# A change to a kernel

A Trainium2 kernel in raw Bass. Each change is traced through the code before it is run; then its result is given, and at the end why.

## The inputs

From the reference program:

~~~python
D_MODEL = 2048
BATCH = 1
SEQ = 256
DEPTH = 1
DEC_BATCH = 8
DEC_SEQ = 8
PAST_LEN = 256
PAGE_SIZE = 128
HEAD_DIM = 128
NSA_HEADS = 8
NSA_KV_HEADS = 2
NSA_GROUP = NSA_HEADS // NSA_KV_HEADS
CMP_LEN = 32
CMP_STRIDE = 16
SEL_BLOCK = 64
SEL_TOP_N = 16
WINDOW = 512
FORCE_BONUS = 1.0e4
MOBA_HEADS = 4
MOBA_BLOCK = 256
MOBA_TOP_K = 3
MEM_HEADS = 4
N_MEM = 256
NSA_Q_BLOCK = 64
MOBA_Q_BLOCK = 32
NSA_WIDTH = NSA_HEADS * HEAD_DIM
NSA_KV_WIDTH = NSA_KV_HEADS * HEAD_DIM
MOBA_WIDTH = MOBA_HEADS * HEAD_DIM
MEM_WIDTH = MEM_HEADS * HEAD_DIM
N_BRANCH = 3
IN_SPLITS = (NSA_WIDTH, 2 * NSA_KV_WIDTH, 2 * NSA_KV_WIDTH, 2 * NSA_KV_WIDTH, 3 * NSA_HEADS, NSA_WIDTH,
             MOBA_WIDTH, 2 * MOBA_WIDTH, MOBA_WIDTH, MEM_WIDTH, MEM_WIDTH, N_BRANCH * D_MODEL)
IN_WIDTH = sum(IN_SPLITS)
RMS_EPS = 1e-6
NEG_INF = -1e30
kernel_name = 'hybrid_nsa_moba_memory_step'
_drawn_inputs = setup_inputs
def setup_inputs(seed: int = 0) -> dict:
    key = jax.random.key(seed)
    ks = jax.random.split(key, 24)
    f32 = jnp.float32
    n_pages = PAST_LEN // PAGE_SIZE
    n_pool = (5 * DEC_BATCH * n_pages + 3) // 4
    win_rows = min(WINDOW, PAST_LEN)
    def nrm(k, shape, scale):
        return jax.random.normal(k, shape, f32) * scale
    page_table = jax.random.permutation(ks[0], n_pool)[:DEC_BATCH * n_pages].reshape(DEC_BATCH, n_pages).astype(jnp.int32)
    return {
        'x_prompt': nrm(ks[1], (BATCH, SEQ, D_MODEL), 1.0),
        'x_sample': nrm(ks[2], (DEC_BATCH, DEC_SEQ, D_MODEL), 1.0),
        'cache_cmp_kv': nrm(ks[3], (DEPTH, n_pool, PAGE_SIZE, 2, NSA_KV_HEADS, HEAD_DIM), 1.0),
        'cache_sel_kv': nrm(ks[4], (DEPTH, n_pool, PAGE_SIZE, 2, NSA_KV_HEADS, HEAD_DIM), 1.0),
        'cache_moba_kv': nrm(ks[5], (DEPTH, n_pool, PAGE_SIZE, 2, MOBA_HEADS, HEAD_DIM), 1.0),
        'cache_win_kv': nrm(ks[6], (DEPTH, DEC_BATCH, win_rows, 2, NSA_KV_HEADS, HEAD_DIM), 1.0),
        'cache_mem_kv': nrm(ks[7], (DEPTH, DEC_BATCH, N_MEM, 2, MEM_HEADS, HEAD_DIM), 1.0),
        'page_table': page_table,
        'mem_prompt': nrm(ks[8], (BATCH, N_MEM, D_MODEL), 1.0),
        'norm_g': 1.0 + nrm(ks[9], (DEPTH, D_MODEL), 0.1),
        'w_in': nrm(ks[10], (DEPTH, D_MODEL, IN_WIDTH), D_MODEL ** -0.5),
        'phi_pos': nrm(ks[11], (DEPTH, 2, CMP_LEN, HEAD_DIM), 0.1),
        'phi_w1': nrm(ks[12], (DEPTH, 2, CMP_LEN, HEAD_DIM, HEAD_DIM), (CMP_LEN * HEAD_DIM) ** -0.5),
        'phi_w2': nrm(ks[13], (DEPTH, 2, HEAD_DIM, HEAD_DIM), HEAD_DIM ** -0.5),
        'mem_norm_g': 1.0 + nrm(ks[14], (DEPTH, D_MODEL), 0.1),
        'w_mem_kv': nrm(ks[15], (DEPTH, D_MODEL, 2 * MEM_WIDTH), D_MODEL ** -0.5),
        'w_br_nsa': nrm(ks[16], (DEPTH, NSA_WIDTH, D_MODEL), NSA_WIDTH ** -0.5),
        'w_br_moba': nrm(ks[17], (DEPTH, MOBA_WIDTH, D_MODEL), MOBA_WIDTH ** -0.5),
        'w_br_mem': nrm(ks[18], (DEPTH, MEM_WIDTH, D_MODEL), MEM_WIDTH ** -0.5),
        'w_out': nrm(ks[19], (DEPTH, D_MODEL, D_MODEL), D_MODEL ** -0.5),
        'final_norm_g': 1.0 + nrm(ks[20], (D_MODEL,), 0.1),
    }
def setup_inputs(seed=0):
    import zlib
    import numpy as np
    out = dict(_drawn_inputs(seed))
    spreads = {}
    factors = {'phi_pos': 5.805}
    for name, (base, spread) in spreads.items():
        noise = np.random.default_rng([zlib.crc32(name.encode()), seed]).standard_normal(out[name].shape)
        drawn = base * np.exp(spread * noise) if base else spread * noise
        out[name] = jnp.asarray(drawn.astype(out[name].dtype))
    for name, factor in factors.items():
        out[name] = (out[name] * factor).astype(out[name].dtype)
    return out
~~~

## The kernel

This version passes the check below. Parts that the changes do not touch are left out, as marked.

~~~python
import numpy as np
import concourse.bass as bass
from concourse import mybir
from contextlib import ExitStack
P = 128
D_MODEL, SEQ, DEC_BATCH, DEC_SEQ, PAST, PAGE = 2048, 256, 8, 8, 256, 128
HD, NSA_H, GROUPS, MOBA_H, MEM_H, N_MEM = 128, 8, 2, 4, 4, 256
REP = NSA_H // GROUPS
CMP_LEN, CMP_STRIDE = 32, 16
N_CMP = SEQ // CMP_STRIDE - 1
EPS = 1e-6
NEG = -1e30
KB = D_MODEL // P
N_SMP = DEC_BATCH * DEC_SEQ
TOK = SEQ + N_SMP
HEADS = NSA_H + MOBA_H + MEM_H
PAGES = PAST // PAGE
KEYS_S = PAST + DEC_SEQ
SEQS = DEC_BATCH + 1
# ... lines 20 to 23 left out
J_K, J_MEM, J_CMP, J_Q, J_PHI, J_V, J_Z, J_G0, J_MRG, J_OUT, J_END = 0, 4, 8, 10, 16, 20, 24, 32, 40, 64, 72
NGP = 32
# ... lines 26 to 31 left out
class Chain:
# ... lines 33 to 40 left out
    def add(self, ins):
# ... lines 42 to 46 left out
    def link(self, ins):
        self.wait(self.add(ins))
    def settle(self):
        self.n, self.at = self.n + self.at, 0
def build(nc, A):
    ctx = ExitStack()
    with ctx:
# ... lines 54 to 63 left out
        def fixed(name, shape, dt=f32):
            t = at(name, shape, dt, top[0])
            top[0] += -(-4 * int(np.prod(shape[1:])) // 32) * 32
            return t
        raw = fixed("raw", [P, 2, KB, P])
        w_hi = fixed("w_hi", [P, 2, KB, P], f32r)
        w_lo = fixed("w_lo", [P, 2, KB, P], f32r)
        h_hi = fixed("h_hi", [P, KB, TOK], f32r)
        h_lo = fixed("h_lo", [P, KB, TOK], f32r)
        ident = fixed("ident", [P, P])
# ... lines 74 to 76 left out
        dist = fixed("dist", [P, 2 * SEQ])
        mask_cmp = fixed("mask_cmp", [P, 2, CMP_STRIDE])
# ... lines 79 to 91 left out
        kc = fixed("kc", [P, SEQS * GROUPS, N_CMP])
# ... lines 93 to 95 left out
        Z_, O_, Q_, K_, V_, G_ = F, F + 20480, F + 40960, F + 61440, F + 81920, F + 94208
# ... lines 97 to 105 left out
        q_t = at("q_t", [P, HEADS, TOK], f32, Q_)
        kv_t = at("kv_t", [P, 16, TOK], f32, K_)
# ... lines 108 to 117 left out
        o_t = at("o_t", [P, HEADS, TOK], f32, O_)
# ... lines 119 to 124 left out
        p_sel = fixed("p_sel", [P, 384])
# ... lines 126 to 130 left out
        pt_x = fixed("pt_x", [P, 2, SEQ])
        vc_g = fixed("vc_g", [P, P])
        z_tmp = fixed("z_tmp", [P, TOK])
        p_c = at("p_c", [P, 2, P], f32, Z_ + 15 * 4 * TOK)
# ... lines 135 to 138 left out
        o_rows = fixed("o_rows", [P, 3, P])
# ... lines 140 to 144 left out
        vs_sel = fixed("vs_sel", [P, 2, 2 * P])
        vs_win = fixed("vs_win", [P, 2, 2 * P])
        vs_moba = fixed("vs_moba", [P, 2, 4 * P])
        vs_mem = fixed("vs_mem", [P, 2, 4 * P])
        assert top[0] <= G_
        top[0] = G_
# ... lines 151 to 158 stand in the diff
        vs_new = fixed("vs_new", [P, 8 * P])
        ptb = [fixed(f"ptb{n}", [P, 3, P]) for n in range(2)]
        top[0] = used_up
        oz = fixed("oz", [P, 2, TOK])
        g12 = fixed("g12", [P, 2, 2, TOK])
        assert top[0] <= F
# ... lines 165 to 173 left out
        bank = [ctx.enter_context(nc.psum_tensor(f"bank{n}", [P, 512], f32)) for n in range(8)]
        W, (S0, S1, S2, P0, P1, OB) = bank[:2], bank[2:]
# ... lines 176 to 179 left out
        raw_ready, hi_ready, lo_ready, mm_done, w_free = [two(n) for n in ("raw_ready", "hi_ready", "lo_ready", "mm_done", "w_free")]
# ... lines 181 to 183 left out
        v_hi_rdy, v_lo_rdy = sem("v_hi_rdy"), sem("v_lo_rdy")
        (gains_in, ones_rdy, wg0_rdy, hi1_rdy, lo1_rdy, x_squared, m_squared, x_summed, m_summed, ss_done, rms_v, rms_r, hi_x, lo_x, hi_m, lo_m, gn_in, gn_rdy, gn_done, gn_copied,
         consts_in, g_turned, g_tanh, g_rows, pages_in, cmp_in, pos_in, own_cmp, hid_x, hid_e, hid_rdy, kc_done,
         kc_rdy, v_turned, v_rows_rdy, kv_out, gate_wr, gate_rd, vnew_wr, win_wr) = [sem(n) for n in (
# ... lines 188 to 190 left out
        (s_ready, vc_rdy, max_rdy, exp_done, p_ready, pt_ready, pt_copied, o_ready, o_copied, z_rdy, z_tanh, z_done, g0_rdy,
         smp_saved, pt_win_copied) = [sem(n) for n in ("s_ready vc_rdy max_rdy exp_done p_ready pt_ready pt_copied o_ready "
# ... lines 193 to 205 left out
        def cross_rows(i, q):
            flat = p_x[:].rearrange("p q n -> p (q n)")
# ... lines 208 to 211 left out
        def _(sp):
# ... lines 213 to 237 left out
            sp.wait_ge(mm_done[0], 2)
# ... lines 239 to 244 left out
            for u in range(2):
                sp.wait_ge(mm_done[u], J_MEM + 5)
# ... lines 247 to 253 left out
            sp.wait_ge(lo_ready[1], J_V + 1)
            for n in range(4):
                sp.dma_start(raw[:, 1, 4 * n:4 * n + 4, :].rearrange("p k c -> p (k c)"),
                             A["stream"][2 * J_V + 1, :, 4 * n * P:(4 * n + 4) * P]).then_inc(v_raw_in[n], 16)
# ... lines 258 to 269 left out
            def load_values(b):
# ... lines 271 to 276 left out
                sp.dma_start(vs_new[0:DEC_SEQ, :], vnew_dram[b * DEC_SEQ:(b + 1) * DEC_SEQ, :]).then_inc(vs_in, 16)
            for i in range(NSA_H):
                weight_tile(1, J_Z + i + 1)
                if i == NSA_H - 1:
                    sp.wait_ge(o_ready, NSA_H)
# ... lines 282 to 285 left out
                if i == NSA_H - 2:
                    sp.wait_ge(s_ready, 3 * NSA_H)
                    sp.wait_ge(kv_out, 32)
                    sp.wait_ge(smp_saved, 2)
# ... lines 290 to 310 left out
        def _(pool):
# ... lines 312 to 315 left out
            pool.wait_ge(mm_done[1], 4)
            pool.dma_start(pages[:], A["page_table"]).then_inc(pages_in, 16)
            for dst, name in ((w_phi2, "phi_w2"), (dist, "dist"), (mask_cmp, "mask_cmp"),
                              (vis_cmp, "vis_cmp"), (slopes, "slopes"), (ident, "ident")):
                pool.dma_start(dst[:], A[name]).then_inc(consts_in, 16)
# ... lines 321 to 324 left out
            for k in range(3):
                for h in range(NSA_H):
                    if k == 0:
                        dst = gate_smpc[h * DEC_SEQ:(h + 1) * DEC_SEQ, :]
                    else:
                        r0 = (k - 1) * 64 + h * DEC_SEQ
                        dst = gate_smp[r0:r0 + DEC_SEQ, :]
                    with nc.allow_non_contiguous_dma(reason="few gates"):
                        pool.dma_start(dst, src[k, h]).then_inc(gate_rd, 16)
            for u in range(2):
                pool.wait_ge(mm_done[u], J_MEM + 5)
            pool.dma_start(cmp_t[:, :, 2 * SEQS, :], A["phi_pos"]).then_inc(pos_in, 16)
            for u in range(2):
                pool.wait_ge(w_free[u], J_CMP + 2 + 1)
            pool.dma_start(A["mem_out"][0:4].rearrange("t p c -> p t c"), kv_t[:, 12:16, 0:N_MEM]).then_inc(kv_out, 16)
            pool.dma_start(A["kv_out"][0:12].rearrange("t p c -> p t c"), kv_t[:, 0:12, :]).then_inc(kv_out, 16)
            for u in range(2):
                pool.wait_ge(w_free[u], J_V + 1)
            nc.gpsimd.tensor_copy(q_smp[:].rearrange("p b h t -> p h b t"), q_t[:, :, SEQ:TOK].rearrange("p h (b t) -> p h b t", t=DEC_SEQ)).then_inc(smp_saved, 1)
            nc.gpsimd.tensor_copy(k_smp[:], kv_t[:, 4:12, SEQ:TOK]).then_inc(smp_saved, 1)
# ... lines 345 to 351 stand in the diff
            pool.wait_ge(s_ready, 3 * NSA_H)
            for b in range(DEC_BATCH):
                if b:
                    pool.wait_ge(bs_ready, 3 * b)
                cols = slice(b * DEC_SEQ, (b + 1) * DEC_SEQ)
                nc.gpsimd.tensor_copy(kt_nsa[:, :, PAST:KEYS_S], k_smp[:, 0:4, cols]).then_inc(b_staged, 1)
                nc.gpsimd.tensor_copy(kt_moba[:, :, PAST:KEYS_S], k_smp[:, 4:8, cols]).then_inc(b_staged, 1)
                nc.gpsimd.tensor_copy(qb_pad[:, :, 0:DEC_SEQ], q_smp[:, b, NSA_H:HEADS, :]).then_inc(b_staged, 1)
                if b == 0:
                    pool.wait_ge(o_ready, NSA_H)
                    nc.gpsimd.memset(vs_new[:], 0.0).then_inc(new_zero, 1)
            for n in range(DEC_BATCH):
                pool.wait_ge(mm_done[1], J_MRG + 2 * n + 2)
                pool.dma_start(A["win_old"][n], A["cache_win"][n]).then_inc(win_wr, 16)
            for u in range(2):
                pool.wait_ge(mm_done[u], J_OUT + 1)
# ... lines 368 to 370 left out
            with pool.Fori(0, KB // 2 - 1) as k:
                for u in range(2):
                    pool.wait_ge(w_free[u], k + (J_OUT + 2))
                    nc.gpsimd.tensor_tensor(y_sq[:, u, :], one(y_t, k * 2 + u), one(y_t, k * 2 + u), ALU.mult).then_inc(y_sums, 1)
                    pool.wait_ge(y_sums, k * 4 + (2 * u + 2))
                    nc.gpsimd.tensor_tensor(y_ss[:], y_ss[:], y_sq[:, u, :], ALU.add).then_inc(y_sums, 1)
            pool.wait_ge(w_free[0], J_END + 1)
            nc.gpsimd.tensor_tensor(y_sq[:, 0, :], y_t[:, KB - 2, :], y_t[:, KB - 2, :], ALU.mult).then_inc(y_sums, 1)
            pool.wait_ge(y_sums, 2 * KB - 2)
            nc.gpsimd.tensor_tensor(y_ss[:], y_ss[:], y_sq[:, 0, :], ALU.add).then_inc(y_sums, 1)
            pool.wait_ge(win_wr, 16 * DEC_BATCH)
            pool.wait_ge(kv_out, 32)
# ... lines 383 to 385 left out
        def _(act):
            def split_hi(u, j):
                act.wait_ge(raw_ready[u], j * 16 + 16)
                act.wait_ge(mm_done[u], j + 1)
                nc.scalar.activation(w_hi[:, u], raw[:, u], ACT.Copy).then_inc(hi_ready[u], 1)
# ... lines 391 to 396 left out
            def high_part(hi, x, gain, n, done):
                for kb in range(4 * n, 4 * n + 4):
                    nc.scalar.activation(hi[:, kb, :], x[:, kb, :], ACT.Identity, scale=gains[:, gain, kb:kb + 1]).then_inc(done, 1)
# ... lines 400 to 407 left out
            for n in range(4):
                act.wait_ge(raw1_in[n], 16)
                nc.scalar.activation(w_hi[:, 1, 4 * n:4 * n + 4], raw[:, 1, 4 * n:4 * n + 4], ACT.Copy).then_inc(hi1_rdy, 1)
# ... lines 411 to 438 left out
            def turned_v(u, n, idx, m, new):
# ... lines 440 to 444 left out
                nc.scalar.activation(v_rows[:, :, bass.ds(idx * P, P)],
                                     tb[:, 0:256].rearrange("p (n d) -> p n d", n=2), ACT.Copy).then_inc(v_rows_rdy, 1)
                if new is None:
                    act.dma_start(A["mem_out"][bass.ds(m + 4, 1)].rearrange("a p c -> p (a c)"), v_tmp[:, u, 0:N_MEM]).then_inc(v_out[u], 16)
                else:
                    act.dma_start(A["kv_out"][bass.ds(m + 12, 1)].rearrange("a p c -> p (a c)"), v_tmp[:, u, :]).then_inc(v_out[u], 16)
# ... lines 451 to 470 left out
            act.wait_ge(mm_done[1], J_V + 1)
            for n in range(4):
                act.wait_ge(v_raw_in[n], 16)
                nc.scalar.activation(w_hi[:, 1, 4 * n:4 * n + 4], raw[:, 1, 4 * n:4 * n + 4], ACT.Copy).then_inc(v_hi_rdy, 1)
            act.sem_inc(hi_ready[1], 1)
            def value_pair(k):
                for u in range(2):
                    split_hi(u, k + (J_V + 1))
                for u in range(2):
                    turned_v(u, k * 2 + (4 + u), k * 2 + u, k * 2 + u, k * 2 + u)
# ... lines 481 to 497 left out
            def sample_exps(b):
# ... lines 499 to 505 left out
                nc.scalar.activation(pb_mem[:], S2[:, 0:N_MEM], ACT.Exp, bias=nmx[:, 3:4], accum_out=sums[:, 3:4]).then_inc(bexp_done, 1)
# ... lines 507 to 516 left out
            for i in range(NSA_H):
                act.wait_ge(pt_ready, i * 3 + 2)
                nc.scalar.activation(pt_ab[:, 1, :], P1[:], ACT.Copy).then_inc(pt_win_copied, 1)
                z_tanh_tile(0, i)
                act.wait_ge(o_ready, i + 1)
                nc.scalar.activation(o_t[:, i, 0:SEQ], OB[:, 0:SEQ], ACT.Copy)
                nc.scalar.activation(o_t[:, i + NSA_H, 0:SEQ], OB[:, SEQ:2 * SEQ], ACT.Copy).then_inc(o_copied, 1)
                if i + 1 < NSA_H:
# ... lines 525 to 528 left out
            def gate0_tile(u, b):
                split_hi(u, b + (J_G0 + 1))
                act.wait_ge(w_free[u], b + (J_G0 + 2))
                nc.scalar.activation(g0_t[:, b * 2 + u, :], g0_t[:, b * 2 + u, :], ACT.Tanh, scale=0.5).then_inc(g0_rdy, 1)
            for b in range(DEC_BATCH):
                gate0_tile(0, b)
# ... lines 535 to 542 stand in the diff
                    act.wait_ge(oz_rdy, h + 1)
                    nc.scalar.activation(oz_hi[:, h, :], oz[:, h % 2, :], ACT.Copy).then_inc(oz_hi_rdy, 1)
            oz_high(0, 4)
            for k in range(KB // 2):
                for br in range(2):
                    for u in range(2):
                        split_hi(u, k * 3 + (J_MRG + br + 1))
                        act.wait_ge(w_free[u], k * 3 + (J_MRG + br + 2))
# ... lines 551 to 553 left out
                for u in range(2):
                    split_hi(u, k * 3 + (J_MRG + 3))
                    act.wait_ge(mrg_rdy, k * 2 + u + 1)
                    nc.scalar.activation(mrg_hi[:, k * 2 + u, :], bt[:, 0, :], ACT.Copy).then_inc(mrg_hi_rdy, 1)
# ... lines 558 to 563 left out
        def _(dve):
            ch = Chain(dve, dve_chain)
            def split_lo(u, j):
                dve.wait_ge(hi_ready[u], j + 1)
                nc.vector.tensor_tensor(w_lo[:, u], raw[:, u], w_hi[:, u].bitcast(f32), ALU.subtract).then_inc(lo_ready[u], 1)
            for u in range(2):
                dve.sem_inc(lo_ready[u], 1)
                dve.sem_inc(w_free[u], 1)
# ... lines 572 to 575 left out
            def root_input(n, total, v_sem):
                nc.vector.tensor_scalar(rt[:, 0, 0:n], total, 1.0 / D_MODEL, EPS, ALU.mult, ALU.add).then_inc(v_sem, 1)
# ... lines 578 to 585 left out
            def low_part(lo, x, hi, gain, n, ready, done):
                for kb in range(4 * n, 4 * n + 4):
                    dve.wait_ge(ready, kb + 1)
                    nc.vector.scalar_tensor_tensor(lo[:, kb, :], x[:, kb, :], gains[:, gain, kb:kb + 1], hi[:, kb, :].bitcast(f32),
                                                   ALU.mult, ALU.subtract).then_inc(done, 1)
            def key_tile(n, bk, j):
                dve.wait_ge(mm_done[n % 2], j + 2)
                nc.vector.tensor_tensor(kv_t[:, 4 + n, :], bk[:, 0:TOK], inv[:], ALU.mult).then_inc(w_free[n % 2], 1)
# ... lines 594 to 600 left out
            def add_quarter(sq, n, squared, summed):
                dve.wait_ge(squared, n + 1)
                nc.vector.tensor_tensor(sq[:, 0:4], sq[:, 0:4], sq[:, 4 * n:4 * n + 4], ALU.add).then_inc(summed, 1)
                dve.wait_ge(summed, n)
            def add_last(sq, total, summed):
                nc.vector.tensor_tensor(sq[:, 0:2], sq[:, 0:2], sq[:, 2:4], ALU.add).then_inc(summed, 1)
                dve.wait_ge(summed, 4)
                nc.vector.tensor_tensor(total, sq[:, 0, :], sq[:, 1, :], ALU.add).then_inc(summed, 1)
# ... lines 609 to 659 left out
            nc.vector.tensor_scalar(gate_rows[:], gate_rows[:], 0.5, 0.5, ALU.mult, ALU.add).then_inc(g_rows, 1)
# ... lines 661 to 664 left out
            for k in range(2):
                for u in range(2):
                    dve.wait_ge(mm_done[u], J_MEM + 2 + k)
                    nc.vector.tensor_tensor(kv_t[:, 12 + 2 * k + u, 0:N_MEM], ((S0, S1), W)[k][u][:, 0:N_MEM], inv_m[:], ALU.mult).then_inc(w_free[u], 1)
                    split_lo(u, J_MEM + 1 + k)
            def value_tile(u, j, m, n, scale):
                dve.wait_ge(mm_done[u], j + 2)
                dve.wait_ge(v_out[u], m * 16 + 16)
                nc.vector.tensor_tensor(v_tmp[:, u, 0:n], W[u][:, 0:n], scale[:, 0:n], ALU.mult).then_inc(w_free[u], 1)
# ... lines 674 to 677 left out
            for k in range(2):
                for u in range(2):
                    dve.wait_ge(mm_done[u], J_CMP + k + 2)
                    ch.link(nc.vector.tensor_tensor(kv_t[:, 2 * k + u, :], W[u][:, 0:TOK], inv[:], ALU.mult))
                    dve.sem_inc(w_free[u], 1)
# ... lines 683 to 687 left out
            def query_tile(u, j, slot):
                dve.wait_ge(mm_done[u], j + 2)
                nc.vector.scalar_tensor_tensor(slot, W[u][:, 0:TOK], SCALE, inv[:], ALU.mult, ALU.mult).then_inc(w_free[u], 1)
# ... lines 691 to 695 left out
            dve.wait_ge(mm_done[1], J_PHI + 1)
            nc.vector.scalar_tensor_tensor(q_t[:, 11, :], W[1][:, 0:TOK], SCALE, inv[:], ALU.mult, ALU.mult).then_inc(w_free[1], 1)
            def hidden_in(c):
                bk = (S0, S1)[c]
                ch.link(nc.vector.tensor_copy(st[:, c:c + 1], bk[:, 289:290]))
                nc.vector.tensor_scalar_add(hx[:, c, 0:270].rearrange("p (q n) -> p q n", n=N_CMP),
                                            bk[:, 1:289].rearrange("p (q n) -> p q n", n=CMP_STRIDE)[:, :, 0:N_CMP],
                                            st[:, c:c + 1]).then_inc(hid_x, 1)
            def hidden_out(c):
                dve.wait_ge(hid_e, c + 1)
                ch.link(nc.vector.tensor_scalar(he[:, c, 0:270], he[:, c, 0:270], 0.5, 0.5, ALU.mult, ALU.add))
                nc.vector.tensor_tensor(hid[:, c, :], hx[:, c, 0:270], he[:, c, 0:270], ALU.mult).then_inc(hid_rdy, 1)
            for k in range(4):
                query_tile(0, J_PHI + k, q_t[:, 12 + k, :])
                dve.wait_ge(mm_done[1], J_PHI + k + 2)
                dve.sem_inc(hi_ready[1], 1)
                dve.sem_inc(lo_ready[1], 1)
                dve.sem_inc(w_free[1], 1)
                if k % 2 == 1:
                    hidden_in(k // 2)
                    hidden_out(k // 2)
            for n in range(4):
                dve.wait_ge(v_hi_rdy, n + 1)
                nc.vector.tensor_tensor(w_lo[:, 1, 4 * n:4 * n + 4], raw[:, 1, 4 * n:4 * n + 4], w_hi[:, 1, 4 * n:4 * n + 4].bitcast(f32),
                                        ALU.subtract).then_inc(v_lo_rdy, 1)
            dve.wait_ge(v_lo_rdy, 4)
# ... lines 722 to 736 stand in the diff
                ch.link(nc.vector.scalar_tensor_tensor(p_win[:], dist[:, 128:512], slope, S1[:, 0:384], ALU.mult, ALU.add))
                nc.vector.reduce_max(nmx[:, 4:5], p_win[:, 0:128], AX, negate=True)
                nc.vector.reduce_max(nmx[:, 5:6], p_win[:, 128:384], AX, negate=True).then_inc(max_rdy, 1)
                if i % REP == 0:
                    nc.vector.tensor_copy(vc_g[0:N_CMP, :], S1[0:N_CMP, 384:512]).then_inc(vc_rdy, 1)
                dve.wait_ge(s_ready, i * 3 + 3)
                if i < MOBA_H:
                    ch.link(nc.vector.scalar_tensor_tensor(p_x[:].rearrange("p q n -> p (q n)")[:, 0:384],
                                                           dist[:, 128:512], slope_x, S2[:, 0:384], ALU.mult, ALU.add))
                    nc.vector.reduce_max(nmx[:, 6:7], cross_rows(i, 0), AX, negate=True)
                    nc.vector.reduce_max(nmx[:, 7:8], cross_rows(i, 1), AX, negate=True).then_inc(max_rdy, 1)
                else:
                    ch.link(nc.vector.scalar_tensor_tensor(p_x[:].rearrange("p q n -> p (q n)"),
                                                           dist[:], slope_x, S2[:],
                                                           ALU.mult, ALU.add))
                    nc.vector.reduce_max(nmx[:, 6:8], p_x[:], AX, negate=True).then_inc(max_rdy, 1)
                dve.wait_ge(exp_done, i * 8 + 6)
                ch.link(nc.vector.reciprocal(rsc[:, 0:6], sums[:, 0:6]))
# ... lines 755 to 760 left out
                scale_p(p_sel[:, 128:384], 3, 1, 1).then_inc(p_ready, 1)
# ... lines 762 to 767 left out
            def sample_softmax(b):
# ... lines 769 to 780 left out
                nc.vector.tensor_copy(vs_new[32:32 + N_CMP, 0:2 * P], S2[32:32 + N_CMP, 256:512]).then_inc(bvc_rdy, 1)
                nc.vector.reduce_max(nmx[:, 3:4], S2[:, 0:N_MEM], AX, negate=True).then_inc(bmax_rdy, 1)
# ... lines 783 to 796 left out
            dve.wait_ge(kv_out, 32)
            dve.wait_ge(hid_rdy, 2)
            nc.vector.memset(vc_g[:], 0.0).then_inc(pc_zero, 1)
            nc.vector.memset(p_c[:], 0.0).then_inc(pc_zero, 1)
            dve.wait_ge(pc_zero, 2)
            prompt_softmax(0)
            for u in range(2):
                value_tile(u, J_V + 3, 5, TOK, inv)
            for u in range(2):
                dve.wait_ge(v_out[u], 16 * 7)
            def z_scaled(u, i):
                dve.wait_ge(mm_done[u], i + (J_Z + 2))
                ch.link(nc.vector.tensor_tensor(z_t[:, i * 2 + u, :], W[u][:, 0:TOK], inv[:], ALU.mult))
                dve.sem_inc(w_free[u], 1)
                dve.sem_inc(z_rdy, 1)
                split_lo(u, i + (J_Z + 1))
            def z_gated(u, i):
                slot = z_t[:, i * 2 + u, :]
                dve.wait_ge(z_tanh, i * 2 + (u + 1))
                nc.vector.scalar_tensor_tensor(slot, z_tmp[:], 1.0, slot, ALU.add, ALU.mult).then_inc(z_done, 1)
            for i in range(NSA_H):
                dve.wait_ge(pt_ready, i * 3 + 1)
                nc.vector.tensor_copy(pt_ab[:, 0, :], P0[:]).then_inc(pt_copied, 1)
                dve.wait_ge(pt_ready, i * 3 + 3)
                cols = 384 if i < MOBA_H else 512
                nc.vector.tensor_copy(pt_x[:].rearrange("p n q -> p (n q)")[:, 0:cols], S2[:, 0:cols]).then_inc(pt_copied, 1)
                z_scaled(0, i)
# ... lines 824 to 830 stand in the diff
                    dve.wait_ge(pb_zero, 2)
                    sample_softmax(0)
                z_gated(0, i)
                z_scaled(1, i)
                z_gated(1, i)
            def gate0_scaled(u, b):
                dve.wait_ge(mm_done[u], b + (J_G0 + 2))
                nc.vector.tensor_tensor(g0_t[:, b * 2 + u, :], W[u][:, 0:TOK], inv[:], ALU.mult).then_inc(w_free[u], 1)
            dve.wait_ge(z_done, HEADS)
            for b in range(DEC_BATCH):
# ... lines 841 to 844 left out
                dve.wait_ge(bpt_ready, b * 3 + 3)
                nc.vector.tensor_copy(ptb_mem[:].rearrange("p n c -> p (n c)"), S2[:, 0:256]).then_inc(bpt_copied, 1)
                gate0_scaled(0, b)
                dve.wait_ge(brow_ready, b + 1)
                nc.vector.tensor_copy(o_rows[:].rearrange("p n c -> p (n c)"), OB[:, 0:384]).then_inc(brow_copied, 1)
# ... lines 850 to 855 stand in the diff
                for h in range(h0, h1, 2):
                    for u in range(2):
                        if h:
                            dve.wait_ge(oz_lo_rdy, h + u - 1)
                        nc.vector.scalar_tensor_tensor(oz[:, u, :], o_t[:, h + u, :], 0.5, z_t[:, h + u, :], ALU.mult,
                                                       ALU.mult).then_inc(oz_rdy, 1)
                    for u in range(2):
                        dve.wait_ge(oz_hi_rdy, h + u + 1)
# ... lines 864 to 870 stand in the diff
                    for u in range(2):
                        dve.wait_ge(mm_done[u], k * 3 + (J_MRG + br + 2))
                        nc.vector.tensor_tensor(g12[:, u, br, :], W[u][:, 0:TOK], inv[:], ALU.mult).then_inc(w_free[u], 1)
                        split_lo(u, k * 3 + (J_MRG + br + 1))
                        if k == 0 and br * 2 + u < 3:
                            oz_split(4 + 4 * (br * 2 + u), 8 + 4 * (br * 2 + u))
                for u in range(2):
                    banks = ((S0, S1, S2), (P0, P1, OB))[u]
                    dve.wait_ge(mm_done[u], k * 3 + (J_MRG + 4))
# ... lines 880 to 882 left out
                    nc.vector.scalar_tensor_tensor(bt[:, 0, :], g0_t[:, k * 2 + u, :], 1.0, banks[0][:, 0:TOK], ALU.add, ALU.mult)
                    ch.link(nc.vector.scalar_tensor_tensor(bt[:, 1, :], g12[:, u, 0, :], 1.0, banks[1][:, 0:TOK], ALU.add, ALU.mult))
                    nc.vector.scalar_tensor_tensor(bt[:, 2, :], g12[:, u, 1, :], 1.0, banks[2][:, 0:TOK], ALU.add,
                                                   ALU.mult).then_inc(w_free[u], 1)
                    ch.link(nc.vector.tensor_tensor(bt[:, 0, :], bt[:, 0, :], bt[:, 1, :], ALU.add))
                    dve.wait_ge(w_free[u], k * 3 + (J_MRG + 4))
                    nc.vector.tensor_tensor(bt[:, 0, :], bt[:, 0, :], bt[:, 2, :], ALU.add).then_inc(mrg_rdy, 1)
# ... lines 890 to 893 left out
            def out_block(u, k):
                dve.wait_ge(mm_done[u], k + (J_OUT + 2))
                nc.vector.scalar_tensor_tensor(one(y_t, k * 2 + u), W[u][:, 0:TOK], 0.5, one(y_t, k * 2 + u), ALU.mult,
                                               ALU.add).then_inc(w_free[u], 1)
# ... lines 898 to 906 left out
            for u in range(2):
                dve.wait_ge(mm_done[u], J_END + 1)
                nc.vector.scalar_tensor_tensor(y_t[:, KB - 2 + u, :], W[u][:, 0:TOK], 0.5, y_t[:, KB - 2 + u, :], ALU.mult,
                                               ALU.add).then_inc(w_free[u], 1)
            dve.wait_ge(w_free[1], J_END + 1)
# ... lines 912 to 914 left out
            nc.vector.tensor_scalar(v, S0[:, 0:3], 1.0 / D_MODEL, EPS, ALU.mult, ALU.add).then_inc(y_v, 1)
# ... lines 916 to 920 left out
            for n in range(3):
                nc.vector.tensor_scalar_mul(y_diag[:, n, :], ident[:], st[:, 3 + n:4 + n]).then_inc(y_turned, 1)
# ... lines 923 to 927 left out
        def _(pe):
            for u in range(2):
                pe.sem_inc(mm_done[u], 1)
            def part(u, j, hi, lo, n, kbs, out=None, first=0, last=KB - 1, spare=False):
                if kbs[0] == 0:
                    pe.wait_ge(lo_ready[u], j + 2)
                    if not spare:
                        pe.wait_ge(w_free[u], j + 1)
                out = W[u] if out is None else out
                for kb in kbs:
                    nc.tensor.matmul(out[:, 0:n], w_hi[:, u, kb, :], hi[:, kb, :], start=(kb == first), stop=False)
                    nc.tensor.matmul(out[:, 0:n], w_hi[:, u, kb, :], lo[:, kb, :], start=False, stop=False)
                    mm = nc.tensor.matmul(out[:, 0:n], w_lo[:, u, kb, :], hi[:, kb, :], start=False, stop=(kb == last))
                if kbs[-1] == KB - 1:
                    mm.then_inc(mm_done[u], 1)
            ALL, PART_A, PART_B, PART_C = range(KB), range(0, 5), range(5, 10), range(10, KB)
# ... lines 944 to 951 left out
            for kb in range(KB):
                if kb % 4 == 0:
                    pe.wait_ge(x_in[kb // 4], 32)
                    pe.wait_ge(wg0_rdy, kb // 4 + 1)
                mm = nc.tensor.matmul(W[0][:, 0:TOK], raw[:, 0, kb, :], x_t[:, kb, :], start=(kb == 0), stop=(kb == KB - 1))
            mm.then_inc(mm_done[0], 1)
# ... lines 958 to 963 left out
            for kb in range(KB):
                if kb % 4 == 0:
                    pe.wait_ge(lo1_rdy, kb // 4 + 1)
                pe.wait_ge(lo_x, kb + 1)
# ... lines 968 to 970 left out
            mm.then_inc(mm_done[1], 1)
# ... lines 972 to 977 left out
            for u in range(2):
                pe.wait_ge(w_free[u], 2)
# ... lines 980 to 988 left out
            for u in range(2):
                pe.wait_ge(w_free[u], 3)
                part(u, J_MEM, m_hi, m_lo, N_MEM, ALL, (S0, S1)[u], spare=True)
            for u in range(2):
                pe.wait_ge(w_free[u], 5)
# ... lines 994 to 996 left out
            with pe.Fori(0, 2) as k:
                for u in range(2):
                    part(u, k + (J_MEM + 2), m_hi, m_lo, N_MEM, ALL)
                for u in range(2):
                    pe.wait_ge(w_free[u], k + (J_MEM + 4))
                    turn_value(u, k * 2 + u, 2)
            for j in range(J_CMP, J_CMP + 2):
                for u in range(2):
                    part(u, j, h_hi, h_lo, TOK, ALL)
            with pe.Fori(0, J_PHI - J_Q) as k:
                for u in range(2):
                    part(u, k + J_Q, h_hi, h_lo, TOK, ALL)
            pe.wait_ge(cmp_in, 16 * PAGES * 2 * DEC_BATCH)
# ... lines 1010 to 1013 left out
            for k in range(4):
                part(0, J_PHI + k, h_hi, h_lo, TOK, ALL)
                c, m = k // 2, k % 2
                out = (S0, S1)[c][:, 1 - m:1 - m + width].rearrange("p (q g n) -> p q g n", g=PAGES, n=PAGE // CMP_STRIDE)
                pe.wait_ge(raw_ready[1], (J_PHI + k) * 16 + 16)
                for s in range(CMP_STRIDE):
                    mm = nc.tensor.matmul(out, raw[:, 1, s, :], blocks[:, c, s], start=(m + s == 0),
                                          stop=(m == 1 and s == CMP_STRIDE - 1), skip_group_check=True)
# ... lines 1022 to 1053 stand in the diff
                mm.then_inc(s_ready, 1)
                c1 = P if i < MOBA_H else SEQ
                if i >= MOBA_H:
                    nc.tensor.matmul(S2[:, 0:P], q_t[:, i + NSA_H, 0:P], kv_t[:, i + 8, P:SEQ], start=True, stop=True)
                nc.tensor.matmul(S2[:, c1 - P:c1], q_t[:, i + NSA_H, 0:P], kv_t[:, i + 8, 0:P], start=True, stop=True)
                nc.tensor.matmul(S2[:, c1:c1 + SEQ], q_t[:, i + NSA_H, P:SEQ], kv_t[:, i + 8, 0:SEQ],
                                 start=True, stop=True).then_inc(s_ready, 1)
            def prompt_turn(i):
                if i == 0:
                    pe.wait_ge(v_rows_rdy, 12 + 2)
                for n, (bk, p) in enumerate(((P0, p_sel), (P1, p_win))):
                    pe.wait_ge(p_ready, i * 3 + (n + 1))
                    nc.tensor.transpose(bk[:, 384:512], p_c[:, n, :], ident[:])
                    for m in range(3):
                        mm = nc.tensor.transpose(bk[:, m * P:(m + 1) * P], p[:, m * P:(m + 1) * P], ident[:])
                    mm.then_inc(pt_ready, 1)
                pe.wait_ge(p_ready, i * 3 + 3)
                if i < MOBA_H:
                    flat = p_x[:].rearrange("p q n -> p (q n)")
                    for m in range(3):
                        mm = nc.tensor.transpose(S2[:, m * P:(m + 1) * P], flat[:, m * P:(m + 1) * P], ident[:])
                else:
                    for kb in range(2):
                        for q in range(2):
                            c0 = P * (kb ^ (1 - q))
                            mm = nc.tensor.transpose(S2[:, kb * SEQ + q * P:kb * SEQ + (q + 1) * P], p_x[:, q, c0:c0 + P], ident[:])
                mm.then_inc(pt_ready, 1)
            def prompt_values(i):
# ... lines 1082 to 1092 left out
                if i < MOBA_H:
                    flat = pt_x[:].rearrange("p n q -> p (n q)")
# ... lines 1095 to 1102 left out
            def sample_scores(b):
# ... lines 1104 to 1113 left out
                for h in range(MOBA_H):
                    mm = nc.tensor.matmul(S1[32 * h:32 * h + 32, 0:KEYS_S], qb_pad[:, h, :], kt_moba[:, h, :], start=True, stop=True)
                mm.then_inc(bs_ready, 1)
                for g in range(GROUPS):
                    h0 = (b * 2 + g) * N_CMP
                    nc.tensor.matmul(S2[32:32 + N_CMP, 256 + g * P:256 + (g + 1) * P], hid[:, 1, h0:h0 + N_CMP], w_phi2[:, 1, :],
                                     start=True, stop=True)
                for h in range(MEM_H):
                    mm = nc.tensor.matmul(S2[32 * h:32 * h + 32, 0:N_MEM], qb_pad[:, MOBA_H + h, :], kt_mem[:, h, :], start=True, stop=True)
                mm.then_inc(bs_ready, 1)
            def sample_turn(b):
                for n, (bk, p) in enumerate(((P0, pb_nsa), (P1, pb_moba), (S2, pb_mem))):
                    pe.wait_ge(bp_ready, b * 3 + (n + 1))
                    for m in range(3 if n < 2 else 2):
                        mm = nc.tensor.transpose(bk[:, m * P:(m + 1) * P], p[:, m * P:(m + 1) * P], ident[:])
                    mm.then_inc(bpt_ready, 1)
            def sample_values(b):
                pe.wait_ge(bpt_copied, b * 3 + 3)
                pe.wait_ge(vs_in, b * 112 + 112)
# ... lines 1133 to 1139 stand in the diff
                        r = slice(32 * n, 32 * n + 32)
                        if m < 2:
                            nc.tensor.matmul(OB[r, 0:P], ptb[0][:, m, r], vs[:, m, n % 2 * P:n % 2 * P + P], start=(m == 0), stop=False)
                        else:
                            nc.tensor.matmul(OB[r, 0:P], ptb[0][:, 2, r], vs_new[:, n * P:(n + 1) * P], start=False, stop=True)
                for m in range(3):
                    for n in range(4):
                        r = slice(32 * n, 32 * n + 32)
                        if m < 2:
                            nc.tensor.matmul(OB[r, P:2 * P], ptb[1][:, m, r], vs_moba[:, m, n * P:(n + 1) * P], start=(m == 0), stop=False)
                        else:
                            nc.tensor.matmul(OB[r, P:2 * P], ptb[1][:, 2, r], vs_new[:, (4 + n) * P:(5 + n) * P], start=False, stop=True)
                for m in range(2):
                    for n in range(4):
                        r = slice(32 * n, 32 * n + 32)
                        mm = nc.tensor.matmul(OB[r, 2 * P:3 * P], ptb_mem[:, m, r], vs_mem[:, m, n * P:(n + 1) * P],
                                              start=(m == 0), stop=(m == 1))
# ... lines 1157 to 1172 stand in the diff
                part(0, i + J_Z, h_hi, h_lo, TOK, PART_B)
                part(0, i + J_Z, h_hi, h_lo, TOK, PART_C)
                prompt_values(i)
# ... lines 1176 to 1182 stand in the diff
                part(0, b + J_G0, h_hi, h_lo, TOK, PART_A)
                sample_turn(b)
                part(0, b + J_G0, h_hi, h_lo, TOK, PART_B)
                part(0, b + J_G0, h_hi, h_lo, TOK, PART_C)
                sample_values(b)
                if b + 1 < DEC_BATCH:
                    sample_scores(b + 1)
                part(1, b + J_G0, h_hi, h_lo, TOK, PART_A)
                sample_columns(b)
                part(1, b + J_G0, h_hi, h_lo, TOK, PART_B)
                part(1, b + J_G0, h_hi, h_lo, TOK, PART_C)
            for k in range(KB // 2):
                for br in range(2):
                    for u in range(2):
                        part(u, k * 3 + (J_MRG + br), h_hi, h_lo, TOK, ALL)
                for u in range(2):
                    banks = ((S0, S1, S2), (P0, P1, OB))[u]
                    j = k * 3 + (J_MRG + 2)
                    for bk, h0, h1 in ((banks[0], 0, 8), (banks[1], 8, 12), (banks[2], 12, 16)):
# ... lines 1202 to 1227 left out
def kernel(**inputs):
# ... lines 1229 to 1252 left out
    dist = np.where(s <= q, s - q, NEG).astype(np.float32)
    dist = np.concatenate([dist[:P, P:], dist[:P, :P], dist[P:]], 1)
    ends = np.arange(N_CMP) * CMP_STRIDE + CMP_LEN - 1
    seen = ends[None, :] <= np.arange(SEQ)[:, None]
    mask_cmp = np.zeros((P, 2, CMP_STRIDE), np.float32)
# ... lines 1258 to 1264 left out
    bias_nsa = np.tile((s_nsa[:, None, None] * d_smp).reshape(64, KEYS_S), (2, 1)).astype(np.float32)
    bias_moba = np.zeros((MOBA_H, 32, KEYS_S), np.float32)
# ... lines 1267 to 1269 left out
    x = np.concatenate([a["x_prompt"].reshape(SEQ, D_MODEL), a["x_sample"].reshape(N_SMP, D_MODEL)], 0)
    w_gn = np.zeros((P, KB, NGP), np.float32)
    w_gn[:, :, :NG] = w_in[:, W_GN:W_GN + NG].reshape(KB, P, NG).transpose(1, 0, 2)
    pos = np.zeros((P, 2, PAST), np.float32)
    pos[:, :, :CMP_LEN] = a["phi_pos"][0].transpose(2, 0, 1)
    host = {
        "w_gn": w_gn, "fold": np.tile(np.eye(NGP, dtype=np.float32), (P // NGP, 1)),
# ... lines 1277 to 1279 left out
        "gains": np.stack([a["norm_g"][0], a["mem_norm_g"][0], a["final_norm_g"]]).reshape(3, KB, P).transpose(2, 0, 1),
        "page_table": a["page_table"].reshape(1, -1),
        "phi_w2": a["phi_w2"][0].transpose(1, 0, 2),
        "phi_pos": pos.reshape(P, 2, PAGES, PAGE // CMP_STRIDE, CMP_STRIDE).swapaxes(3, 4).reshape(P, 2, PAST),
        "cmp_pages": cmp_c.transpose(0, 2, 4, 3, 1).reshape(n_pool, 2, HD, GROUPS, PAGE // CMP_STRIDE, CMP_STRIDE
                                                            ).swapaxes(4, 5).reshape(n_pool, 2, HD, GROUPS, PAGE),
        "sel_k": keys_t(sel_c[:, :, 0]), "sel_v": sel_c[:, :, 1].reshape(n_pool, PAGE, -1),
        "moba_k": keys_t(moba_c[:, :, 0]), "moba_v": moba_c[:, :, 1].reshape(n_pool, PAGE, -1),
        "win_k": keys_t(win_c[:, :, 0]), "win_v": win_c[:, :, 1].reshape(DEC_BATCH, 2, P, -1),
# ... lines 1289 to 1296 stand in the diff
    nc = bacc.Bacc("TRN2", target_bir_lowering=False, num_devices=1)
    A, arrays = {"n_pool": n_pool}, {}
    for name, v in host.items():
        arrays["in_" + name] = np.ascontiguousarray(v)
        A[name] = nc.dram_tensor("in_" + name, v.shape, mybir.dt.from_np(v.dtype), kind="ExternalInput").ap()
    for name, shape in out_shapes.items():
# ... lines 1303 to 1308 left out
    def pick(ks, vs):
        both = np.stack([kv[:, ks], kv[:, vs]], 1)
        return both[:SEQ][None, None], both[SEQ:].reshape(1, DEC_BATCH, DEC_SEQ, 2, -1, HD)
# ... lines 1312 to 1315 left out
    win_all = np.concatenate([res["out_win_old"].reshape(1, DEC_BATCH, PAST, 2, GROUPS, HD), win_s], 2)
# ... lines 1317 to 1319 left out
    return tuple(np.ascontiguousarray(v) for v in out)
~~~

## The check

Each version is built for the chip and then run in the instruction-level simulator with its race detector on. The run must end, and the outputs must be finite and agree with the reference within bounds. A version can fail by a data race, a semaphore race, a deadlock, NaN or inf, wrong values, a read of memory that it has not written, or a refusal by the build. The simulator fills memory that was never written with NaN and refuses most reads of bytes that still belong to an earlier tile.

## Change 1, to the kernel above

~~~diff
--- before.py
+++ after.py
@@ -151,8 +151,7 @@
         bias_nsa = fixed("bias_nsa", [P, KEYS_S])
         bias_moba = fixed("bias_moba", [P, KEYS_S])
         qb_pad = fixed("qb_pad", [P, 8, 32])
-        pick_nsa = fixed("pick_nsa", [P, 64])
-        pick_x = fixed("pick_x", [P, 32])
+        o_win = fixed("o_win", [P, 64])
         ptb_mem = fixed("ptb_mem", [P, 2, P])
         assert top[0] <= G_ + 4608
         top[0] = G_ + 4608
@@ -345,7 +344,7 @@
             pool.wait_ge(v_rows_rdy, 12 + 2)
             pool.dma_start(vnew_dram, v_new[64:P].rearrange("p t d -> p (t d)")).then_inc(vnew_wr, 16)
             pool.wait_ge(vnew_wr, 16)
-            for dst, name in ((bias_nsa, "bias_nsa"), (bias_moba, "bias_moba"), (pick_nsa, "pick_nsa"), (pick_x, "pick_x")):
+            for dst, name in ((bias_nsa, "bias_nsa"), (bias_moba, "bias_moba")):
                 pool.dma_start(dst[:], A[name]).then_inc(bias_in, 16)
             nc.gpsimd.memset(qb_pad[:], 0.0).then_inc(pad_zero, 1)
             pool.wait_ge(pad_zero, 1)
@@ -535,8 +534,9 @@
                 if b + 1 < DEC_BATCH:
                     sample_exps(b + 1)
                 act.wait_ge(bo_ready, b + 1)
-                nc.scalar.activation(o_t[:, :, SEQ + b * DEC_SEQ:SEQ + (b + 1) * DEC_SEQ],
-                                     OB[:, 384:512].rearrange("p (h t) -> p h t", t=DEC_SEQ), ACT.Copy).then_inc(bo_copied, 1)
+                nc.scalar.activation(o_win[:], OB[:, 64:P], ACT.Copy).then_inc(bo_copied, 1)
+                nc.scalar.activation(o_t[:, NSA_H:HEADS, SEQ + b * DEC_SEQ:SEQ + (b + 1) * DEC_SEQ],
+                                     OB[:, P:3 * P].rearrange("p (h t) -> p h t", t=32)[:, :, 0:DEC_SEQ], ACT.Copy).then_inc(bo_copied, 1)
                 gate0_tile(1, b)
             def oz_high(h0, h1):
                 for h in range(h0, h1):
@@ -722,15 +722,20 @@
             dve.sem_inc(lo_ready[1], 1)
             dve.wait_ge(kc_done, 1)
             nc.vector.tensor_copy(kc[:].rearrange("p s n -> p (s n)"), S2[:, 0:270]).then_inc(kc_rdy, 1)
+            dve.wait_ge(kv_out, 32)
+            dve.wait_ge(smp_saved, 2)
+            for g in range(GROUPS):
+                own = S2[:, (2 * DEC_BATCH + g) * N_CMP:(2 * DEC_BATCH + g + 1) * N_CMP]
+                nc.vector.tensor_copy(kv_t[:, 3 + g, TOK - N_CMP:TOK], own)
+                nc.vector.tensor_copy(kv_t[:, 4 + g, SEQ:SEQ + N_CMP], own).then_inc(kc_rdy, 1)
             def prompt_softmax(i):
                 slope = slopes[:, i:i + 1]
                 slope_x = slopes[:, i + NSA_H:i + NSA_H + 1]
                 dve.wait_ge(s_ready, i * 3 + 1)
-                ch.link(nc.vector.tensor_tensor(p_c[:, :, 0:N_CMP],
-                                                S0[:, 384:416].rearrange("p (q n) -> p q n", q=2)[:, :, 0:N_CMP],
-                                                mask_cmp[:, :, 0:N_CMP], ALU.add))
+                nc.vector.tensor_tensor(p_c[:, 0, 0:N_CMP], S0[:, 0:N_CMP], mask_cmp[:, 0, 0:N_CMP], ALU.add)
+                ch.link(nc.vector.tensor_tensor(p_c[:, 1, 0:N_CMP], S0[:, 384 + N_CMP:384 + 2 * N_CMP], mask_cmp[:, 1, 0:N_CMP], ALU.add))
                 nc.vector.reduce_max(nmx[:, 0:2], p_c[:, :, 0:N_CMP], AX, negate=True).then_inc(max_rdy, 1)
-                ch.link(nc.vector.scalar_tensor_tensor(p_sel[:], dist[:, 128:512], slope, S0[:, 0:384], ALU.mult, ALU.add))
+                ch.link(nc.vector.scalar_tensor_tensor(p_sel[:], dist[:, 128:512], slope, S0[:, N_CMP:384 + N_CMP], ALU.mult, ALU.add))
                 nc.vector.reduce_max(nmx[:, 2:3], p_sel[:, 0:128], AX, negate=True)
                 nc.vector.reduce_max(nmx[:, 3:4], p_sel[:, 128:384], AX, negate=True).then_inc(max_rdy, 1)
                 dve.wait_ge(s_ready, i * 3 + 2)
@@ -824,7 +829,7 @@
                 if i + 1 < NSA_H:
                     prompt_softmax(i + 1)
                 else:
-                    dve.wait_ge(bias_in, 64)
+                    dve.wait_ge(bias_in, 32)
                     dve.wait_ge(gate_rd, 24 * 16)
                     nc.vector.memset(pb_nsa[:, KEYS_S:3 * P], 0.0).then_inc(pb_zero, 1)
                     nc.vector.memset(pb_moba[:, KEYS_S:3 * P], 0.0).then_inc(pb_zero, 1)
@@ -850,6 +855,11 @@
                 split_lo(0, b + (J_G0 + 1))
                 if b + 1 < DEC_BATCH:
                     sample_softmax(b + 1)
+                dve.wait_ge(bo_ready, b + 1)
+                dve.wait_ge(bo_copied, 3 * b + 2)
+                nc.vector.tensor_tensor(o_t[:, 0:NSA_H, SEQ + b * DEC_SEQ:SEQ + (b + 1) * DEC_SEQ],
+                                        OB[:, 0:64].rearrange("p (h t) -> p h t", t=DEC_SEQ),
+                                        o_win[:].rearrange("p (h t) -> p h t", t=DEC_SEQ), ALU.add).then_inc(bo_copied, 1)
                 gate0_scaled(1, b)
                 split_lo(1, b + (J_G0 + 1))
             def oz_split(h0, h1):
@@ -864,7 +874,7 @@
                         nc.vector.tensor_tensor(oz_lo[:, h + u, :], oz[:, u, :], oz_hi[:, h + u, :].bitcast(f32),
                                                 ALU.subtract).then_inc(oz_lo_rdy, 1)
             dve.wait_ge(o_copied, NSA_H)
-            dve.wait_ge(bo_copied, DEC_BATCH)
+            dve.wait_ge(bo_copied, 3 * DEC_BATCH)
             oz_split(0, 4)
             for k in range(KB // 2):
                 for br in range(2):
@@ -1022,32 +1032,35 @@
                 mm.then_inc(mm_done[1], 1)
             pe.wait_ge(hid_rdy, 1)
             nc.tensor.matmul(S2[:, 0:270], w_phi2[:, 0, :], hid[:, 0, :], start=True, stop=True).then_inc(kc_done, 1)
-            def value_pair(k):
-                for u in range(2):
-                    if u and isinstance(k, int) and k == 0:
-                        pe.wait_ge(w_free[1], J_V + 1)
-                        for kb in ALL:
-                            if kb % 4 == 0:
-                                pe.wait_ge(v_lo_rdy, kb // 4 + 1)
-                            nc.tensor.matmul(W[1][:, 0:TOK], w_hi[:, 1, kb, :], h_hi[:, kb, :], start=(kb == 0), stop=False)
-                            nc.tensor.matmul(W[1][:, 0:TOK], w_hi[:, 1, kb, :], h_lo[:, kb, :], start=False, stop=False)
-                            mm = nc.tensor.matmul(W[1][:, 0:TOK], w_lo[:, 1, kb, :], h_hi[:, kb, :], start=False, stop=(kb == KB - 1))
-                        mm.then_inc(mm_done[1], 1)
-                    else:
-                        part(u, k + J_V, h_hi, h_lo, TOK, ALL)
+            def turn_pair(k):
                 for u in range(2):
                     pe.wait_ge(w_free[u], k + (J_V + 2))
                     turn_value(u, k * 2 + (u + 4), 3)
+            def first_value_pair():
+                part(0, J_V, h_hi, h_lo, TOK, ALL)
+                pe.wait_ge(w_free[1], J_V + 1)
+                for kb in ALL:
+                    if kb % 4 == 0:
+                        pe.wait_ge(v_lo_rdy, kb // 4 + 1)
+                    nc.tensor.matmul(W[1][:, 0:TOK], w_hi[:, 1, kb, :], h_hi[:, kb, :], start=(kb == 0), stop=False)
+                    nc.tensor.matmul(W[1][:, 0:TOK], w_hi[:, 1, kb, :], h_lo[:, kb, :], start=False, stop=False)
+                    mm = nc.tensor.matmul(W[1][:, 0:TOK], w_lo[:, 1, kb, :], h_hi[:, kb, :], start=False, stop=(kb == KB - 1))
+                mm.then_inc(mm_done[1], 1)
+            def value_pair(k):
+                part(0, k + J_V, h_hi, h_lo, TOK, range(0, 3))
+                turn_pair(k - 1)
+                part(0, k + J_V, h_hi, h_lo, TOK, range(3, KB))
+                part(1, k + J_V, h_hi, h_lo, TOK, ALL)
             def prompt_scores(i):
                 g = i // REP
-                for q in range(2):
-                    nc.tensor.matmul(S0[:, 384 + 16 * q:384 + 16 * q + N_CMP], q_t[:, i, q * P:(q + 1) * P],
-                                     kc[:, 2 * DEC_BATCH + g, :], start=True, stop=True)
-                for bk, tile_k in ((S0, g + 4), (S1, g + 6)):
-                    nc.tensor.matmul(bk[:, 0:128], q_t[:, i, 0:P], kv_t[:, tile_k, 0:P], start=True, stop=True)
-                    mm = nc.tensor.matmul(bk[:, 128:384], q_t[:, i, P:SEQ], kv_t[:, tile_k, 0:SEQ], start=True, stop=True)
-                    if bk is S0:
-                        mm.then_inc(s_ready, 1)
+                flat = kv_t[:].rearrange("p a c -> p (a c)")
+                k0 = (g + 4) * TOK
+                c0 = N_CMP + P
+                nc.tensor.matmul(S0[:, 0:c0], q_t[:, i, 0:P], flat[:, k0 - N_CMP:k0 + P], start=True, stop=True)
+                nc.tensor.matmul(S0[:, c0:c0 + SEQ + N_CMP], q_t[:, i, P:SEQ], flat[:, k0:k0 + SEQ + N_CMP],
+                                 start=True, stop=True).then_inc(s_ready, 1)
+                nc.tensor.matmul(S1[:, 0:128], q_t[:, i, 0:P], kv_t[:, g + 6, 0:P], start=True, stop=True)
+                mm = nc.tensor.matmul(S1[:, 128:384], q_t[:, i, P:SEQ], kv_t[:, g + 6, 0:SEQ], start=True, stop=True)
                 if i % REP == 0:
                     mm = nc.tensor.matmul(S1[0:N_CMP, 384:512], hid[:, 1, (2 * DEC_BATCH + g) * N_CMP:(2 * DEC_BATCH + g + 1) * N_CMP],
                                           w_phi2[:, 1, :], start=True, stop=True)
@@ -1133,7 +1146,7 @@
                 pe.wait_ge(bvc_rdy, b + 1)
                 if b == 0:
                     pe.wait_ge(o_copied, NSA_H)
-                pe.wait_ge(bo_copied, b)
+                pe.wait_ge(bo_copied, 3 * b)
                 for m in range(3):
                     for n in range(4):
                         vs = (vs_sel, vs_win)[n // 2]
@@ -1157,16 +1170,16 @@
                 mm.then_inc(brow_ready, 1)
             def sample_columns(b):
                 pe.wait_ge(brow_copied, b + 1)
-                pe.wait_ge(bo_copied, b)
-                nc.tensor.matmul(OB[:, 384:448], o_rows[:, 0, :], pick_nsa[:], start=True, stop=True)
-                nc.tensor.matmul(OB[:, 448:480], o_rows[:, 1, :], pick_x[:], start=True, stop=True)
-                nc.tensor.matmul(OB[:, 480:512], o_rows[:, 2, :], pick_x[:], start=True, stop=True).then_inc(bo_ready, 1)
-            value_pair(0)
+                for m in range(3):
+                    mm = nc.tensor.transpose(OB[:, m * P:(m + 1) * P], o_rows[:, m, :], ident[:])
+                mm.then_inc(bo_ready, 1)
+            first_value_pair()
             with pe.Fori(1, 3) as k:
                 value_pair(k)
-            pe.wait_ge(kc_rdy, 1)
+            pe.wait_ge(kc_rdy, 3)
             prompt_scores(0)
             value_pair(3)
+            turn_pair(3)
             for i in range(NSA_H):
                 part(0, i + J_Z, h_hi, h_lo, TOK, PART_A)
                 prompt_turn(i)
@@ -1176,7 +1189,7 @@
                 if i + 1 < NSA_H:
                     prompt_scores(i + 1)
                 else:
-                    pe.wait_ge(bias_in, 64)
+                    pe.wait_ge(bias_in, 32)
                     sample_scores(0)
                 part(1, i + J_Z, h_hi, h_lo, TOK, ALL)
             for b in range(DEC_BATCH):
@@ -1289,8 +1302,6 @@
         "mem_k": keys_t(mem_c[:, :, 0]), "mem_v": mem_c[:, :, 1].reshape(DEC_BATCH, 2, P, -1),
         "cache_win": win_c.reshape(DEC_BATCH, PAST, -1),
         "dist": dist, "mask_cmp": mask_cmp, "vis_cmp": vis, "slopes": slopes,
-        "pick_nsa": np.tile(np.eye(64, dtype=np.float32), (2, 1)),
-        "pick_x": np.kron(np.eye(4), np.eye(32, DEC_SEQ)).astype(np.float32),
         "bias_nsa": bias_nsa, "bias_moba": bias_moba.reshape(P, KEYS_S), "ident": np.eye(P, dtype=np.float32),
     }
     out_shapes = {"y_out": (KB, P, TOK), "kv_out": (20, P, TOK), "mem_out": (8, P, N_MEM), "win_old": (DEC_BATCH, PAST, 4 * HD)}
~~~

### Trace

1. Hunks in order.
- Allocation: `o_win` [P,64] replaces `pick_nsa` and `pick_x`; `ptb_mem` moves down.
- Pool: two bias DMAs instead of four.
- ACT: OB[:,64:128] goes to `o_win`, OB[:,128:384] to `o_t` heads 8 to 15; two `bo_copied` increments.
- DVE: compressed keys go into the sample columns of `kv_t`; `kc_rdy` reaches 3; `p_c` and `p_sel` read S0 at new columns.
- DVE: `bias_in` waits become 32, a new add writes `o_t` heads 0 to 7, and the final `bo_copied` wait is 24.
- PE: the value turns are delayed by one pair, scores use two wide S0 matmuls, and `sample_columns` becomes three transposes into OB.
- Host: the pick arrays go.

2. Space: 1056 + 1056 + 1024 + 256 + 1024 = 4416 bytes, at most 4608. The old sum was 4544. `vs_new` still begins at G_ + 4608, so it does not move. `o_win` is written by ACT before DVE reads it.

3. `bias_in`: 2 DMAs of 16 give 32, and both printed waits, on DVE and PE, say 32. Another wait in an omitted part is not visible. `A["pick_nsa"]` and its partner have no remaining printed use.

4. Do the compressed keys overwrite live data? With TOK 320 and N_CMP 15, g=0 writes tile 3 columns 305:320 and tile 4 columns 256:271; g=1 writes tile 4 columns 305:320 and tile 5 columns 256:271. These four ranges are disjoint. Their readers are the `kv_out` DMA over tiles 0 to 11 and the Pool copy of `kv_t[:, 4:12, SEQ:TOK]`. DVE waits `kv_out` 32 and `smp_saved` 2, both totals of all their increments. The full DMA count means that the transfers have landed, as the Trainium skill's DMA page says. The overwritten bytes are saved first.

5. Can these waits hang? Pool needs `w_free[u]` at least J_V+1 = 21. Query tile 19 on u=0 brings `w_free[0]` to 21. On u=1, tile 15 brings 17 and four `sem_inc`s bring 21. All of these precede the new waits in DVE order, and the output DMAs need only 11. Nothing printed on Pool before its copies needs a later DVE instruction, so the waits are met.

6. Source slices: (16+g)*15 gives S2[240:255] and S2[255:270], the prompt columns of `kc`. `kc_rdy` counts 1 for `kc` and 1 per g, and PE waits 3. The first copy of each g has no increment, but VectorE is a strict FIFO and the second follows it. S2 is next overwritten by `prompt_scores(0)`, after `kc_rdy` 3.

7. Score layout, g=0: k0 = 1280. The first matmul takes flat[1265:1408], 143 columns, so S0[0:15] is compressed and S0[15:143] is the first key block. The second takes flat[1280:1551], 271 columns, into S0[143:414]: 256 keys at 143:399, then compressed at 399:414. DVE reads S0[0:15], S0[399:414] and S0[15:399] = 384 columns for `p_sel`. For g=1, k0 = 1600 and the prefix is tile 4's tail. All 414 columns fit in one bank of 512. The operand steps by one element along a partition inside `kv_t`, so dim 0 stays the partition. `s_ready` still gets three increments per head.

8. Is the unlinked first `p_c` add read stale? The second add is linked and waited before `reduce_max`; it completes after the first on the FIFO. Both write disjoint q slices. The values are the same scores plus the same masks.

9. Value turns. k=1: `part(0, 21, range(0, 3))` waits `lo_ready[0]` 23 and `w_free[0]` 22, then `turn_pair(0)` waits `w_free[0]` and `w_free[1]` 22. Tile 20 supplies both. ACT's `value_pair(0)` emits both high splits before `turned_v`, so the split that PE needs does not sit behind the turn. The range 0:3 does not increment `mm_done`; range 3:16 ends at kb 15 and increments once. Start is only at kb 0. k=2 is the same one tile later.

10. k=3: `prompt_scores(0)`, three kb of tile 23, then `turn_pair(2)` on `w_free` 24, supplied by value tile 22. ACT's turn for pair 2 waits for that, and PE does not wait for exps there. `turn_pair(3)` needs `w_free` 25, supplied after `prompt_softmax(0)`. PE's matmuls of tile 23 do not depend on that softmax. Where DVE performs the split for tile 23 is in omitted lines. The calls run for pairs 0, 1, 2 and 3 once each.

11. Can delayed turns meet changed memory? `v_tmp[:, u]` is rewritten by `value_tile` only after its `v_out` wait; that DMA is issued by ACT after its turn copy. The bank inside `turn_value` is left out. It cannot be W[u]: `part` has no wait for ACT's bank copy before writing W[u] again, in either version. Whether it might be S0 to S2, which now hold head 0's scores when pair 2 turns, the printed lines do not show. The delayed operand `k - 1` is a plain register expression.

12. `sample_columns`: PE waits `brow_copied` b+1, so DVE has read OB[:,0:384] before the transposes overwrite it. OB[d, c] is row c. Rows 0:64 are selection and 64:128 window, two groups of 32 each, which the add joins as the old doubled identity did. Rows 128:256 and 256:384 are four heads each, stride 32, first 8 kept, giving heads 8 to 15. Shapes are [P,8,8] on both sides. The fp32 transposes use the fp32 identity as elsewhere.

13. Bank order on OB: ACT reads after `bo_ready` b+1; DVE waits `bo_copied` 3b+2. b=0: 2 means both ACT reads. b=3: 11 = 9 + 2. b=7: 23, then the add makes 24, the final wait. ACT cannot run ahead, since `bo_ready` b+2 needs `sample_values(b+1)`, which waits 3(b+1). So no other mix of increments meets a count. ACT and DVE never read OB together, and the same chain protects `o_win` from being overwritten early.

14. Cycle check: DVE's add of b follows `sample_softmax(b+1)`. That needs scores b+1, issued by PE before `sample_columns(b)`, and exps b+1, issued by ACT before its `bo_ready` wait. `part(1, ..., PART_A)` needs tile b's low split, made at the end of trip b-1. PE's `bo_copied` 3(b+1) wait comes in the next trip, after part(0) and the turns. Part(0) uses `split_lo(0, ...)`, emitted before the add; `sample_turn(b+1)` uses softmax b+1, also before it. No cycle forms. At b=7 there is no further softmax.

15. Weighing: no certain fault was found. The riskiest new access is the overwriting of `kv_t` sample columns, closed by `dve.wait_ge(kv_out, 32)` and `dve.wait_ge(smp_saved, 2)`. The remaining doubt is the omitted bank of `turn_value` and an unseen `bias_in` or `kc_rdy` user. The forecast is a pass.

Verdict before the run: it passes the check (chance of passing: 84 in 100).

### Result

The version passed the check. It also gave the right result on a Trainium2 chip.

## Why change 1 passed

A near version failed with a data race:

~~~text
PsumBankConflict: PSUM bank conflict (core 0): DVE READ(bank7) and the earlier Activation READ(bank7) both use PSUM bank 7, partitions 0-31, and nothing orders them: the earlier instruction is Activation instruction #269 and engine DVE is only synchronized with Activation instructions through #268.
Prior Instruction I-2111 : ACT Activation out=[dt.float32@o_t_96_set+2816:[[5120, 128], [320, 8], [1, 8]]] in=[dt.float32@bank7_set+128:[[512, 128], [32, 8], [1, 8]], 0, 1, 0] func=ActivationFunctionType.Copy  update:S[bo_copied]++1
[cut]
~~~

From that version to this one:

~~~diff
--- before.py
+++ after.py
@@ -857,5 +857,5 @@
                     sample_softmax(b + 1)
                 dve.wait_ge(bo_ready, b + 1)
-                dve.wait_ge(bo_copied, 3 * b + 1)
+                dve.wait_ge(bo_copied, 3 * b + 2)
                 nc.vector.tensor_tensor(o_t[:, 0:NSA_H, SEQ + b * DEC_SEQ:SEQ + (b + 1) * DEC_SEQ],
                                         OB[:, 0:64].rearrange("p (h t) -> p h t", t=DEC_SEQ),
~~~

The easiest place to break is OB, which is bank 7, after the three transposes. ACT now reads it twice, OB[:, 64:P] into `o_win` and OB[:, P:3 * P] into heads 8 to 15, and DVE reads OB[:, 0:64] in its add. DVE needs only the first ACT result as data, so `3 * b + 1` looks sufficient.

The near version had that wait. Its message names the second ACT read (bank7+128, output at o_t+2816 = 8*320 + 256, so b = 0) against the DVE read, with DVE synchronized only through the ACT instruction before it. The byte ranges are disjoint and both accesses are reads. The rule is in the PSUM page of the Trainium skill: two engines on one bank and 32-partition quadrant at once collide, reads included. The message applies the same rule.

`dve.wait_ge(bo_copied, 3 * b + 2)` waits for both ACT reads. The count cannot be met by other increments: each trip adds two from ACT and one from DVE, and ACT's next pair needs the next `bo_ready`, behind PE's wait for 3(b+1) in `sample_values(b + 1)`. That PE wait also holds the next write of OB until all three reads are done.

The trace in hindsight. The forecast was right. Step 13 decided it: for b = 0 it reads the value 2 as both ACT reads, recounts 11 at b = 3, 23 and then 24 at b = 7, and states that ACT and DVE do not read OB together. Step 15 ranked the `kv_t` overwrite as the riskiest access; the near run shows that the OB wait is tight by one. Step 11 rests on the left-out body of `turn_value`, and step 10 leaves the split of tile 23 to omitted lines. The simulator pass and the correct chip result show no fault from these, nor from an unseen user of `bias_in` or `kc_rdy`.

To carry over. When a read of a PSUM bank is split between two engines, count the wait so that it covers every earlier read of that bank by the other engine, not only the one whose result is needed.
